# Hybrid layer: two attentions, a gated recurrence, gated feed-forward and final norm

A Trainium2 kernel in Tile, and a series of changes to it. Each change is traced through the code, then its result is given.

The kernel runs 256 positions of width 1024 through a mixing layer and a feed-forward layer, with the weights streamed as 77 chunks through a ring of three `raw` buffers. After the first two chunks, which the opening loop splits itself, `split_to` turns each half chunk into an F32R high part on the scalar engine and a low part on the vector engine, and `mm3` adds three matmul products in one of four `psA` banks. Attention scores, the recurrence, the mixing layer's `norm_split` calls and `diff_final` are registered with `at` under a chunk position and written by `side(pos)` after that chunk, in the order of registration. Each tag of the `big` pool is a single slot that the tiles of that tag use in turn, a later tile waiting until every access to the earlier one is done. Tile derives all semaphores from the order in which the code writes and reads the tiles.

## The inputs

The reference program's inputs, by name, type and shape:

~~~text
x: float32 [1, 256, 1024]
norm_mix_g: float32 [1, 1024]
w_in: float32 [1, 1024, 8192]
b_gate: float32 [1, 3072]
rg_conv_w: float32 [1, 4, 1024]
rg_conv_b: float32 [1, 1024]
rg_w_a: float32 [1, 16, 64, 64]
rg_b_a: float32 [1, 1024]
rg_w_x: float32 [1, 16, 64, 64]
rg_b_x: float32 [1, 1024]
rg_lambda: float32 [1, 1024]
diff_lq1: float32 [1, 64]
diff_lk1: float32 [1, 64]
diff_lq2: float32 [1, 64]
diff_lk2: float32 [1, 64]
diff_subln_g: float32 [1, 128]
w_branch_a: float32 [1, 512, 1024]
w_branch_b: float32 [1, 1024, 1024]
w_branch_c: float32 [1, 512, 1024]
w_out: float32 [1, 1024, 1024]
norm_ffn_g: float32 [1, 1024]
ffn_up: float32 [1, 1024, 5632]
ffn_conv_w: float32 [1, 3, 5632]
ffn_conv_b: float32 [1, 5632]
ffn_down: float32 [1, 2816, 1024]
final_norm_g: float32 [1024]
~~~

## The kernel

This version passes the check below.

~~~python
from contextlib import ExitStack
import concourse.bass as bass
import concourse.tile as tile
from concourse import mybir
from concourse.masks import make_identity
from concourse._compat import with_exitstack
F32 = mybir.dt.float32
F32R = mybir.dt.float32r
AF = mybir.ActivationFunctionType
ALU = mybir.AluOpType
P = 128
S = 256
D = 1024
KD = D // P
DFF = 2816
NFF = DFF // P
CH = 2048
HC = CH // 2
RAW_BUFS = 3
W_BUFS = 4
WARM = 8
EPS = 1e-6
BIG = 1e36
W_IN_OFF = dict(qa=0, ka=512, va=1024, qc=1536, kc=2048, vc=2560, rx=3072, rg=4096,
                g0=5120, g1=6144, g2=7168)
ORDER = [(_n, _i) for _n, _c in (("rx", 4), ("qa", 2), ("ka", 2), ("va", 2), ("qc", 2), ("kc", 2), ("vc", 2),
                                 ("g0", 4), ("ba", 2), ("g2", 4), ("bc", 2), ("rg", 4), ("g1", 4), ("bb", 4),
                                 ("wo", 4)) for _i in range(_c)]
FFN_ORDER = []
for _j in range(NFF // 2 + 2):
    if _j < NFF // 2:
        FFN_ORDER += [("up", 2 * _j), ("up", 2 * _j + 1)]
    if _j >= 2:
        FFN_ORDER += [("dn", _j - 2)]
ORDER = ORDER + FFN_ORDER
NCHUNK = len(ORDER)
PC = {}
_n = 0
for _name, _w in (("lam", 8), ("cw", 32), ("cb", 8), ("ba", 8), ("bx", 8), ("bg", 24),
                  ("sub", 1), ("gffn", 8), ("fw", 3 * 44), ("fb", 44)):
    PC[_name] = _n
    _n += _w
NPC = _n
@with_exitstack
def hybrid_trunk(ctx: ExitStack, tc: tile.TileContext, x, wts, par, rgw, lqk, gf, out):
    nc = tc.nc
    V, A, G, T = nc.vector, nc.scalar, nc.gpsimd, nc.tensor
    const = ctx.enter_context(tc.tile_pool(name="const", bufs=1))
    big = ctx.enter_context(tc.tile_pool(name="big", bufs=1))
    rawp = ctx.enter_context(tc.tile_pool(name="rawp", bufs=RAW_BUFS))
    wsp = ctx.enter_context(tc.tile_pool(name="wsp", bufs=W_BUFS))
    work = ctx.enter_context(tc.tile_pool(name="work", bufs=2))
    psA = ctx.enter_context(tc.tile_pool(name="psA", bufs=4, space=bass.MemoryType.PSUM))
    psB = ctx.enter_context(tc.tile_pool(name="psB", bufs=4, space=bass.MemoryType.PSUM))
    def mm_bank(name):
        return psA.tile([P, 512], F32, name=name, tag="mm")
    def at_bank(name):
        return psB.tile([P, 512], F32, name=name, tag="at")
    raws, his, los = {}, {}, {}
    state = {"load": 0, "split": 0}
    def load_to(n):
        while state["load"] < min(n, NCHUNK):
            i = state["load"]
            raws[i] = rawp.tile([P, CH], F32, name=f"raw{i}", tag="raw")
            nc.sync.dma_start(raws[i], wts[i])
            state["load"] += 1
    def split_to(n):
        while state["split"] < min(n, 2 * NCHUNK):
            i = state["split"]
            raw = raws[i // 2][:, (i % 2) * HC:(i % 2 + 1) * HC]
            his[i] = wsp.tile([P, HC], F32R, name=f"whi{i}", tag="whi")
            los[i] = wsp.tile([P, HC], F32R, name=f"wlo{i}", tag="wlo")
            A.activation(his[i], raw, AF.Copy)
            V.tensor_tensor(los[i], raw, his[i].bitcast(F32), ALU.subtract)
            state["split"] += 1
    def half(i, e, name):
        assert ORDER[i][0] == name, (i, ORDER[i], name)
        load_to(i + RAW_BUFS)
        split_to(2 * i + e + W_BUFS)
        return his.pop(2 * i + e), los.pop(2 * i + e)
    def mm3(ps, wh, wl, ah, al, start, stop, **kw):
        T.matmul(ps, lhsT=wh, rhs=ah, start=start, stop=False, **kw)
        T.matmul(ps, lhsT=wh, rhs=al, start=False, stop=False, **kw)
        T.matmul(ps, lhsT=wl, rhs=ah, start=False, stop=stop, **kw)
    xg_in = big.tile([P, KD * S + KD], F32, name="xg_in", tag="s0")
    xt = xg_in[:, KD:].rearrange("p (k s) -> p k s", k=KD)
    gmix = xg_in[:, 0:KD]
    raws[0] = rawp.tile([P, CH], F32, name="raw0", tag="raw")
    raws[1] = rawp.tile([P, CH], F32, name="raw1", tag="raw")
    state["load"] = 2
    nc.sync.dma_start(raws[0][:, 0:256], wts[0, :, 0:256])
    lo = 0
    for k, n in ((0, 1), (1, 1), (2, 2), (4, 2), (6, 2)):
        hi = KD + (k + n) * S
        nc.sync.dma_start(xg_in[:, lo:hi], x[:, lo:hi])
        lo = hi
        c0 = (k % 4) * 512
        if k == 0:
            nc.sync.dma_start(raws[0][:, 256:512], wts[0, :, 256:512])
        else:
            nc.sync.dma_start(raws[k // 4][:, c0:c0 + 512 * n], wts[k // 4, :, c0:c0 + 512 * n])
    par_s = const.tile([P, NPC], F32, name="par_s")
    nc.sync.dma_start(par_s, par)
    load_to(RAW_BUFS)
    rgw_s = big.tile([P, 16, P], F32, name="rgw_s", tag="s10")
    lqk_s = const.tile([P, 4, 64], F32, name="lqk_s")
    nc.sync.dma_start(lqk_s, bass.AP(tensor=lqk.tensor, offset=lqk.offset, ap=[[0, P], [64, 4], [1, 64]]))
    def pc(name, j, n=1):
        return par_s[:, PC[name] + j:PC[name] + j + n]
    ones = const.tile([P, P], F32, name="ones")
    V.memset(ones, 1.0)
    warm = at_bank("warm")
    for _ in range(WARM):
        T.matmul(warm[:, 0:P], lhsT=ones, rhs=ones, start=True, stop=True)
    eps_s = const.tile([P, 1], F32, name="eps_s")
    V.memset(eps_s, EPS)
    ident = const.tile([P, P], F32, name="ident")
    make_identity(nc, ident)
    dist = const.tile([P, S], F32, name="dist")
    qsc = const.tile([P, 4], F32, name="qsc")
    for h in range(8):
        G.memset(qsc[64 * (h % 2):64 * (h % 2) + 64, h // 2:h // 2 + 1], -0.125 * 2.0 ** (h + 1))
    xgh = big.tile([P, KD, S], F32R, name="xgh", tag="s1")
    xgl = big.tile([P, KD, S], F32R, name="xgl", tag="s2")
    def scaled_split(hi, lo, src, gain, ks):
        for k in ks:
            A.activation(hi[:, k, :], src[:, k, :], AF.Copy, scale=gain[:, k:k + 1])
            V.scalar_tensor_tensor(lo[:, k, :], src[:, k, :], gain[:, k:k + 1], hi[:, k, :].bitcast(F32),
                                   op0=ALU.mult, op1=ALU.subtract)
    def newton(y, m, t, r, ss_ap, scale):
        A.activation(y, ss_ap, AF.Abs_reciprocal_sqrt, bias=eps_s, scale=scale)
        V.tensor_scalar(m, ss_ap, -0.5 * scale, -0.5 * EPS, op0=ALU.mult, op1=ALU.add)
        V.tensor_tensor(t, y, y, ALU.mult)
        V.tensor_tensor(t, m, t, ALU.mult)
        V.scalar_tensor_tensor(r, t, 1.5, y, op0=ALU.add, op1=ALU.mult)
    def rstd_of(ss_ap, n, scale, name):
        m = work.tile([P, n], F32, name=name + "m", tag="nt_m", bufs=1)
        y = work.tile([P, n], F32, name=name + "y", tag="nt_y", bufs=1)
        t = work.tile([P, n], F32, name=name + "t", tag="nt_t", bufs=1)
        r = work.tile([P, n], F32, name=name + "r", tag="rstd", bufs=1)
        newton(y, m, t, r, ss_ap, scale)
        return r
    def sumsq_bcast(sq, k, src, name, later=False):
        A.activation(sq[:, k:k + 2, :], src[:, k:k + 2, :], AF.Square)
        if k:
            (G if k < 6 else V).tensor_tensor(sq[:, 0:2, :], sq[:, 0:2, :], sq[:, k:k + 2, :], ALU.add)
        if k == 6 and not later:
            return sumsq_mm(sq, name)
    def sumsq_mm(sq, name):
        ps = at_bank(name + "ss")
        T.matmul(ps[:, :S], lhsT=ones, rhs=sq[:, 0, :], start=True, stop=False)
        return ps[:, :S], T.matmul(ps[:, :S], lhsT=ones, rhs=sq[:, 1, :], start=False, stop=True)
    rx_banks = [mm_bank(f"rxb{b}") for b in range(2)]
    for k in range(KD):
        scaled_split(xgh, xgl, xt, gmix, [k])
        if k % 2 == 0:
            his[k // 2] = wsp.tile([P, HC], F32R, name=f"whi{k // 2}", tag="whi")
            los[k // 2] = wsp.tile([P, HC], F32R, name=f"wlo{k // 2}", tag="wlo")
        wh = his[k // 2][:, (k % 2) * 512:(k % 2 + 1) * 512]
        wl = los[k // 2][:, (k % 2) * 512:(k % 2 + 1) * 512]
        raw = raws[k // 4][:, (k % 4) * 512:(k % 4 + 1) * 512]
        for c in (slice(0, 256), slice(256, 512)) if k == 0 else (slice(0, 512),):
            A.activation(wh[:, c], raw[:, c], AF.Copy)
            V.tensor_tensor(wl[:, c], raw[:, c], wh[:, c].bitcast(F32), ALU.subtract)
        for t in range(4):
            mm3(rx_banks[t // 2][:, (t % 2) * S:(t % 2 + 1) * S], wh[:, t * P:(t + 1) * P], wl[:, t * P:(t + 1) * P],
                xgh[:, k, :], xgl[:, k, :], start=(k == 0 and t % 2 == 0), stop=(k == KD - 1 and t % 2 == 1),
                skip_group_check=True)
    state["split"] = 4
    load_to(4)
    split_to(6)
    sq1 = big.tile([P, KD, S], F32, name="sq1", tag="s7")
    for k in range(0, KD, 2):
        ss1 = sumsq_bcast(sq1, k, xt, "n1")
    ss1, ss1_mm = ss1
    rstd1 = rstd_of(ss1, S, 1.0 / D, "n1")
    gffn = pc("gffn", 0, 8)
    G.iota(dist, pattern=[[-1, S]], base=P, channel_multiplier=1, allow_small_or_imprecise_dtypes=True)
    G.affine_select(out=dist, in_=dist, pattern=[[-1, S]], compare_op=ALU.is_ge, fill=BIG, base=P,
                    channel_multiplier=1)
    def T_chunk(i, name, ah, al, evac, nk=KD, kouter=False):
        nt = HC // (nk * P)
        ps = None
        if kouter:
            hv = [half(i, e, name) for e in range(2)]
            ps = mm_bank(f"mm{i}")
            for k in range(KD):
                for t in range(2):
                    w = slice(k * P, (k + 1) * P)
                    mm3(ps[:, t * S:(t + 1) * S], hv[t][0][:, w], hv[t][1][:, w], ah[:, k, :], al[:, k, :],
                        start=(k == 0 and t == 0), stop=(k == KD - 1 and t == 1), skip_group_check=True)
            evac(ps, ORDER[i][1] * 2)
            return
        for e in range(2):
            wh, wl = half(i, e, name)
            wh4 = wh.rearrange("p (t k c) -> p t k c", k=nk, c=P)
            wl4 = wl.rearrange("p (t k c) -> p t k c", k=nk, c=P)
            for t in range(nt):
                o = (e * nt + t) % 2
                if o == 0:
                    ps = mm_bank(f"mm{i}_{e}{t}")
                for k in range(nk):
                    mm3(ps[:, o * S:(o + 1) * S], wh4[:, t, k, :], wl4[:, t, k, :],
                        ah[:, k, :], al[:, k, :], start=(k == 0), stop=(k == nk - 1))
                if o == 1:
                    evac(ps, ORDER[i][1] * 2 * nt + e * nt + t - 1)
    SP = S + 3
    rx = big.tile([P, KD, SP], F32, name="rx", tag="s5")
    G.memset(rx[:, :, 0:3], 0.0)
    def rx_evac(ps, t):
        V.tensor_tensor(rx[:, t:t + 2, 3:], ps.rearrange("p (t s) -> p t s", t=2),
                        rstd1[:, None, :].to_broadcast([P, 2, S]), ALU.mult)
    hh = big.tile([P, KD, S], F32R, name="hh", tag="s3")
    hl = big.tile([P, KD, S], F32R, name="hl", tag="s4")
    hf = big.tile([P, KD, S], F32, name="hf", tag="s6")
    def norm_split(hf, hh, hl, src, gain, rstd, k):
        for j in (k, k + 1):
            V.scalar_tensor_tensor(hf[:, j, :], src[:, j, :], gain[:, j:j + 1], rstd, op0=ALU.mult, op1=ALU.mult)
        s = slice(k, k + 2)
        A.activation(hh[:, s, :], hf[:, s, :], AF.Copy)
        V.tensor_tensor(hl[:, s, :], hf[:, s, :], hh[:, s, :].bitcast(F32), ALU.subtract)
    rx_evac(rx_banks[0], 0)
    rx_evac(rx_banks[1], 2)
    pos = 2
    for c in range(2):
        with tc.issue_after(ss1_mm.ins):
            T_chunk(pos, "rx", xgh, xgl, rx_evac)
        pos += 1
    load_to(7)
    nc.sync.dma_start(rgw_s, rgw)
    sm = const.tile([P, 12, 8], F32, name="sm")
    lam_c = pc("lam", 0, 8)
    A.activation(sm[:, 0], lam_c, AF.Abs)
    A.activation(sm[:, 1], sm[:, 0], AF.Exp, scale=-1.0)
    G.tensor_scalar(sm[:, 2], sm[:, 1], 2.0, None, op0=ALU.add)
    V.reciprocal(sm[:, 3], sm[:, 2])
    G.tensor_tensor(sm[:, 4], sm[:, 1], sm[:, 3], ALU.mult)
    G.tensor_tensor(sm[:, 5], sm[:, 4], sm[:, 4], ALU.mult)
    G.tensor_scalar(sm[:, 6], sm[:, 5], 1.0 / 17, 1.0 / 15, op0=ALU.mult, op1=ALU.add)
    for n in (13, 11, 9, 7, 5, 3, 1):
        G.tensor_tensor(sm[:, 6], sm[:, 6], sm[:, 5], ALU.mult)
        G.tensor_scalar(sm[:, 6], sm[:, 6], 1.0 / n, None, op0=ALU.add)
    G.tensor_tensor(sm[:, 6], sm[:, 6], sm[:, 4], ALU.mult)
    G.tensor_scalar(sm[:, 7], lam_c, -1.0, 0.0, op0=ALU.mult, op1=ALU.max)
    G.tensor_scalar(sm[:, 6], sm[:, 6], 2.0, None, op0=ALU.mult)
    G.tensor_tensor(sm[:, 8], sm[:, 6], sm[:, 7], ALU.add)
    G.tensor_scalar(sm[:, 9], sm[:, 8], 2.0, None, op0=ALU.mult)
    G.tensor_scalar(sm[:, 10], sm[:, 8], -4.0, None, op0=ALU.mult)
    hb = const.tile([P, 40], F32, name="hb")
    G.tensor_scalar(hb, par_s[:, PC["ba"]:PC["ba"] + 40], 0.5, None, op0=ALU.mult)
    lsc = work.tile([P, 4, 64], F32, name="lsc", tag="nt_t", bufs=1)
    lam_s = const.tile([P, 6], F32, name="lam_s")
    for m in range(2):
        V.tensor_tensor(lsc[:, m], lqk_s[:, 2 * m], lqk_s[:, 2 * m + 1], ALU.mult)
        V.tensor_reduce(lam_s[:, m:m + 1], lsc[:, m], mybir.AxisListType.X, ALU.add)
    A.activation(lam_s[:, 2:4], lam_s[:, 0:2], AF.Exp)
    V.scalar_tensor_tensor(lam_s[:, 4:5], lam_s[:, 2:3], 0.8 - 0.6, lam_s[:, 3:4], op0=ALU.add, op1=ALU.subtract)
    V.tensor_scalar(lam_s[:, 5:6], pc("sub", 0), 1.0 - (0.8 - 0.6), None, op0=ALU.mult)
    xr = big.tile([P, KD, S], F32, name="xr", tag="s6")
    tr = big.tile([P, KD, S], F32, name="tr", tag="s7")
    ti = big.tile([P, KD, S], F32, name="ti", tag="s9")
    def conv_tile(t):
        A.activation(xr[:, t, :], rx[:, t, 3:], AF.Identity, bias=pc("cb", t), scale=pc("cw", 24 + t))
        for j in range(3):
            V.scalar_tensor_tensor(xr[:, t, :], rx[:, t, j:j + S], pc("cw", 8 * j + t), xr[:, t, :],
                                   op0=ALU.mult, op1=ALU.add)
    def rg_gate(t):
        ps = at_bank(f"rgg{t}")
        T.matmul(ps[:, 0:S], lhsT=rgw_s[:, t, :], rhs=xr[:, t, :], start=True, stop=True)
        T.matmul(ps[:, S:], lhsT=rgw_s[:, 8 + t, :], rhs=xr[:, t, :], start=True, stop=True)
        A.activation(tr[:, t, :], ps[:, 0:S], AF.Tanh, bias=hb[:, t:t + 1], scale=0.5)
        A.activation(ti[:, t, :], ps[:, S:], AF.Tanh, bias=hb[:, 8 + t:9 + t], scale=0.5)
    t2 = big.tile([P, KD, S], F32, name="t2", tag="s2")
    u0 = big.tile([P, KD, S], F32, name="u0", tag="s0")
    nu = big.tile([P, KD, S], F32, name="nu", tag="s1")
    def rg_a(t):
        A.activation(t2[:, t, :], tr[:, t, :], AF.Tanh, bias=sm[:, 9, t:t + 1], scale=sm[:, 9, t:t + 1])
        A.activation(u0[:, t, :], tr[:, t, :], AF.Exp, bias=sm[:, 10, t:t + 1], scale=sm[:, 10, t:t + 1])
    def rg_b(s):
        V.tensor_scalar(u0[:, s], u0[:, s], 0.5, 0.5, op0=ALU.mult, op1=ALU.add)
        V.scalar_tensor_tensor(nu[:, s], t2[:, s], 1.0, u0[:, s], op0=ALU.add, op1=ALU.mult)
        V.scalar_tensor_tensor(nu[:, s], nu[:, s], 2.0, u0[:, s], op0=ALU.subtract, op1=ALU.mult)
        V.scalar_tensor_tensor(u0[:, s], t2[:, s], 1.0, nu[:, s], op0=ALU.subtract, op1=ALU.mult)
        V.scalar_tensor_tensor(ti[:, s], ti[:, s], 1.0, xr[:, s], op0=ALU.add, op1=ALU.mult)
        V.tensor_tensor(ti[:, s], ti[:, s], nu[:, s], ALU.mult)
    def rg_c():
        A.activation(t2, t2, AF.Sqrt)
    def rg_d(s):
        V.tensor_tensor(ti[:, s], ti[:, s], t2[:, s], ALU.mult)
        for t in range(s.start, s.stop):
            V.tensor_tensor_scan(tr[:, t, :], u0[:, t, :], ti[:, t, :], 0.0, ALU.mult, ALU.add)
    qk = big.tile([P, 8, S], F32R, name="qka", tag="q0")
    va = big.tile([P, 2, 512], F32, name="va", tag="q2")
    vc = big.tile([P, 2, 512], F32, name="vc", tag="q5")
    qkf = big.tile([P, 8, S], F32, name="qkf", tag="s7")
    att = {}
    for n, tq, tk, t1, t2_ in (("a", None, None, "s0", "s9"), ("c", "q6", "q7", "s1", "s2")):
        att[n] = dict(
            qh=qk[:, 0:4, :] if n == "a" else big.tile([P, 4, S], F32R, name="qh" + n, tag=tq),
            kl=qk[:, 4:8, :] if n == "a" else big.tile([P, 4, S], F32R, name="kl" + n, tag=tk),
            ql=big.tile([P, 4, S], F32R, name="ql" + n, tag="q3"),
            kh=big.tile([P, 4, S], F32R, name="kh" + n, tag="q4"),
            QS=big.tile([P, 8, S], F32R, name="QS" + n, tag=t1),
            KS=big.tile([P, 8, S], F32R, name="KS" + n, tag=t2_))
    def two(ps):
        return ps.rearrange("p (t s) -> p t s", t=2)
    def stack(dst, row, src):
        for o in range(2):
            nc.sync.dma_start(dst[row:row + 64, o::2, :].bitcast(F32), src[64 * o:64 * o + 64, :, :].bitcast(F32))
    def qk_raw(what):
        hi, lo, f = (att["a"]["qh"], att["a"]["ql"], qkf[:, 0:4, :]) if what == "q" else \
            (att["a"]["kh"], att["a"]["kl"], qkf[:, 4:8, :])
        def g(ps, t):
            p = slice(t, t + 2)
            if what == "q":
                for e in range(2):
                    V.scalar_tensor_tensor(f[:, t + e, :], ps[:, e * S:(e + 1) * S], qsc[:, t + e:t + e + 1], rstd1,
                                           op0=ALU.mult, op1=ALU.mult)
            else:
                V.tensor_tensor(f[:, p, :], two(ps), rstd1[:, None, :].to_broadcast([P, 2, S]), ALU.mult)
            A.activation(hi[:, p, :], f[:, p, :], AF.Copy)
            V.tensor_tensor(lo[:, p, :], f[:, p, :], hi[:, p, :].bitcast(F32), ALU.subtract)
        return g
    def qc_evac(ps, t):
        hi, lo = att["c"]["qh"], att["c"]["ql"]
        for e in range(2):
            sc = -0.125 * 4.0 ** (t + e + 1)
            A.activation(hi[:, t + e, :], ps[:, e * S:(e + 1) * S], AF.Copy, scale=sc)
            V.scalar_tensor_tensor(lo[:, t + e, :], ps[:, e * S:(e + 1) * S], sc, hi[:, t + e, :].bitcast(F32),
                                   op0=ALU.mult, op1=ALU.subtract)
    def kc_evac(ps, t):
        hi, lo = att["c"]["kh"], att["c"]["kl"]
        p = slice(t, t + 2)
        A.activation(hi[:, p, :], two(ps), AF.Copy)
        V.tensor_tensor(lo[:, p, :], two(ps), hi[:, p, :].bitcast(F32), ALU.subtract)
    def stack_q(n):
        stack(att[n]["QS"], 0, att[n]["qh"])
        stack(att[n]["QS"], 64, att[n]["ql"])
    def stack_k(n):
        stack(att[n]["KS"], 0, att[n]["kh"])
        stack(att[n]["KS"], 64, att[n]["kh"])
    def v_chunks(i, name, dst):
        banks = [mm_bank(f"{name}{s}") for s in range(2)]
        for q in range(4):
            wh, wl = half(i + q // 2, q % 2, name)
            wh3 = wh.rearrange("p (k c) -> p k c", c=512)
            wl3 = wl.rearrange("p (k c) -> p k c", c=512)
            for kk in range(2):
                k = 2 * q + kk
                for s in range(2):
                    hs, ls = hh[:, k, s * P:(s + 1) * P], hl[:, k, s * P:(s + 1) * P]
                    T.matmul(banks[s], lhsT=hs, rhs=wh3[:, kk], start=(k == 0), stop=False)
                    T.matmul(banks[s], lhsT=hs, rhs=wl3[:, kk], start=False, stop=False)
                    T.matmul(banks[s], lhsT=ls, rhs=wh3[:, kk], start=False, stop=(k == 7))
        for s in range(2):
            A.activation(dst[:, s, :], banks[s], AF.Copy)
    def att_scores(n, u, sl, st, name):
        t, o = u // 2, 64 * (u % 2)
        d = att[n]
        ps = at_bank(name + "s")
        for j in range(2):
            o_ = ps[:, j * S:(j + 1) * S]
            T.matmul(o_, lhsT=d["QS"][:, u, j * P:(j + 1) * P], rhs=d["KS"][:, u, :], start=True, stop=False)
            T.matmul(o_, lhsT=d["qh"][o:o + 64, t, j * P:(j + 1) * P], rhs=d["kl"][o:o + 64, t, :], start=False,
                     stop=True)
        mn = work.tile([P, 6], F32, name=name + "mn", tag="mn", bufs=8)
        pr = work.tile([P, 384], F32, name=name + "p", tag="pr", bufs=5)
        for j, (a, b, na) in enumerate(((0, P, P), (P, P + S, 0))):
            V.tensor_tensor_reduce(out=pr[:, a:b], in0=ps[:, j * S:j * S + b - a], in1=dist[:, na:na + b - a], scale=2.0 ** -sl,
                                   scalar=3e38, op0=ALU.add, op1=ALU.min, accum_out=mn[:, j:j + 1])
        for j, (a, b) in enumerate(((0, P), (P, P + S))):
            A.activation(pr[:, a:b], pr[:, a:b], AF.Exp, bias=mn[:, j:j + 1], scale=-1.0,
                         accum_out=mn[:, 2 + j:3 + j])
        V.reciprocal(mn[:, 4:6], mn[:, 2:4])
        st[name] = (pr, mn)
    def moba_norm(st, name):
        pr, mn = st[name]
        V.tensor_scalar(pr[:, 0:P], pr[:, 0:P], mn[:, 4:5], None, op0=ALU.mult)
        V.tensor_scalar(pr[:, P:], pr[:, P:], mn[:, 5:6], None, op0=ALU.mult)
    def diff_norm(st, n0, n1):
        p0, m0 = st[n0]
        p1, m1 = st[n1]
        V.tensor_scalar(m1[:, 4:6], m1[:, 4:6], lam_s[:, 4:5], None, op0=ALU.mult)
        for j, (a, b) in enumerate(((0, P), (P, P + S))):
            V.tensor_scalar(p1[:, a:b], p1[:, a:b], m1[:, 4 + j:5 + j], None, op0=ALU.mult)
            V.scalar_tensor_tensor(p0[:, a:b], p0[:, a:b], m0[:, 4 + j:5 + j], p1[:, a:b],
                                   op0=ALU.mult, op1=ALU.subtract)
    def transpose_probs(st, name):
        pr, _ = st[name]
        ps = at_bank(name + "t")
        for j in range(3):
            T.transpose(ps[:, j * P:(j + 1) * P], pr[:, j * P:(j + 1) * P], ident)
        pt = work.tile([P, 384], F32, name=name + "pt", tag="pt", bufs=4)
        A.activation(pt, ps[:, 0:384], AF.Copy)
        st[name + "pt"] = pt
    def att_av(ps, v, c0, w, pt):
        T.matmul(ps, lhsT=v[:, 0, c0:c0 + w], rhs=pt[:, 0:S], start=True, stop=False)
        T.matmul(ps[:, P:S], lhsT=v[:, 1, c0:c0 + w], rhs=pt[:, S:384], start=False, stop=True)
    yah = big.tile([P, 4, S], F32R, name="yah", tag="y0")
    yal = big.tile([P, 4, S], F32R, name="yal", tag="y1")
    ych = big.tile([P, 4, S], F32R, name="ych", tag="y2")
    ycl = big.tile([P, 4, S], F32R, name="ycl", tag="y3")
    ocs = big.tile([P, 8, S], F32, name="ocs", tag="s10")
    oc, sqc = ocs[:, 0:4, :], ocs[:, 4:8, :]
    sta = {}
    def moba_pair_out(p):
        ps = at_bank(f"oa{p}")
        for e in range(2):
            h = 2 * p + e
            att_av(ps[64 * e:64 * e + 64, 0:S], va, 64 * h, 64, sta.pop(f"a{h}pt"))
        A.activation(yah[:, p, :], ps[:, 0:S], AF.Copy)
        V.tensor_tensor(yal[:, p, :], ps[:, 0:S], yah[:, p, :].bitcast(F32), ALU.subtract)
    def diff_out(h):
        ps = at_bank(f"oc{h}")
        att_av(ps[:, 0:S], vc, P * h, P, sta.pop(f"c{h}0pt"))
        A.activation(sqc[:, h, :], ps[:, 0:S], AF.Square)
        A.activation(oc[:, h, :], ps[:, 0:S], AF.Copy)
    def diff_final():
        y = big.tile([P, 4, S], F32, name="sly", tag="q2")
        m = big.tile([P, 4, S], F32, name="slm", tag="q3")
        t = big.tile([P, 4, S], F32, name="slt", tag="q4")
        for half in range(2):
            ps = at_bank(f"ssc{half}")
            s = slice(2 * half, 2 * half + 2)
            for e in range(2):
                T.matmul(ps[:, e * S:(e + 1) * S], lhsT=ones, rhs=sqc[:, 2 * half + e, :], start=True, stop=True)
            psv = ps.rearrange("p (t s) -> p t s", t=2)
            newton(y[:, s], m[:, s], t[:, s], y[:, s], psv, 1.0 / P)
        for half in range(2):
            s = slice(2 * half, 2 * half + 2)
            V.scalar_tensor_tensor(oc[:, s, :], oc[:, s, :], lam_s[:, 5:6], y[:, s], op0=ALU.mult, op1=ALU.mult)
            A.activation(ych[:, s, :], oc[:, s, :], AF.Copy)
            V.tensor_tensor(ycl[:, s, :], oc[:, s, :], ych[:, s, :].bitcast(F32), ALU.subtract)
    def rg_y(s):
        if s.start == 0:
            yb["h"] = big.tile([P, KD, S], F32R, name="ybh", tag="s1")
            yb["l"] = big.tile([P, KD, S], F32R, name="ybl", tag="s2")
        V.scalar_tensor_tensor(tr[:, s], tr[:, s], -1.0, gr[:, s], op0=ALU.mult, op1=ALU.mult)
        A.activation(yb["h"][:, s], tr[:, s], AF.Copy)
        V.tensor_tensor(yb["l"][:, s], tr[:, s], yb["h"][:, s].bitcast(F32), ALU.subtract)
    yb = {}
    sides = {}
    def at(slot, f, *a):
        sides.setdefault(slot, []).append((f, a))
    def side(slot):
        for f, a in sides.pop(slot, []):
            f(*a)
    def scores_a(h):
        att_scores("a", h, h + 1, sta, f"a{h}")
        moba_norm(sta, f"a{h}")
    def scores_c(h):
        for m in range(2):
            att_scores("c", 2 * h + m, 2 * h + 2, sta, f"c{h}{m}")
        diff_norm(sta, f"c{h}0", f"c{h}1")
    for j in range(4):
        at(4 + j, norm_split, hf, hh, hl, xt, gmix, rstd1, 2 * j)
    for t in range(8):
        at(8 + t, conv_tile, t)
        at(16 + t // 2, rg_gate, t)
        at(20 + 3 * t // 8, rg_a, t)
    at(5, stack_q, "a")
    at(7, stack_k, "a")
    at(11, stack_q, "c")
    at(13, stack_k, "c")
    for i, h in enumerate(range(8)):
        g = 10 + 3 * i // 4
        at(g, scores_a, h)
        at(g + 2, transpose_probs, sta, f"a{h}")
        if h % 2:
            at(g + 4, moba_pair_out, h // 2)
    for h in range(4):
        g = 16 + 4 * h // 3
        at(g, scores_c, h)
        at(g + 1, transpose_probs, sta, f"c{h}0")
        at(g + 3, diff_out, h)
    for j in range(4):
        s = slice(2 * j, 2 * j + 2)
        at(21 + j, rg_b, s)
        at(26 + j, rg_d, s)
        at(31 + j, rg_y, s)
    at(25, rg_c)
    at(23, diff_final)
    for c in range(2):
        T_chunk(pos, "qa", xgh, xgl, qk_raw("q")); side(pos); pos += 1
    for c in range(2):
        T_chunk(pos, "ka", xgh, xgl, qk_raw("k")); side(pos); pos += 1
    v_chunks(pos, "va", va); side(pos); side(pos + 1); pos += 2
    for c in range(2):
        T_chunk(pos, "qc", hh, hl, qc_evac); side(pos); pos += 1
    for c in range(2):
        T_chunk(pos, "kc", hh, hl, kc_evac); side(pos); pos += 1
    v_chunks(pos, "vc", vc); side(pos); side(pos + 1); pos += 2
    gt = {}
    def gate_evac(b):
        g = gt[b] = big.tile([P, KD, S], F32, name=f"g{b}", tag="s5")
        def f(ps, t):
            for e in range(2):
                A.activation(g[:, t + e, :], ps[:, e * S:(e + 1) * S], AF.Tanh,
                             bias=hb[:, 16 + 8 * b + t + e:17 + 8 * b + t + e], scale=0.5)
        return f
    ge = gate_evac(0)
    for c in range(4):
        T_chunk(pos, "g0", hh, hl, ge); side(pos); pos += 1
    mg = big.tile([P, KD, S], F32, name="mg", tag="q0")
    def br_evac(b):
        def f(ps, t):
            g = gt[b][:, t:t + 2, :]
            psv = ps.rearrange("p (t s) -> p t s", t=2)
            if b == 0:
                V.scalar_tensor_tensor(mg[:, t:t + 2, :], g, 1.0, psv, op0=ALU.add, op1=ALU.mult)
                return
            V.scalar_tensor_tensor(g, g, 1.0, psv, op0=ALU.add, op1=ALU.mult)
            V.tensor_tensor(mg[:, t:t + 2, :], mg[:, t:t + 2, :], g, ALU.add)
            if b == 1:
                A.activation(mh[:, t:t + 2, :], mg[:, t:t + 2, :], AF.Copy)
                V.tensor_tensor(ml[:, t:t + 2, :], mg[:, t:t + 2, :], mh[:, t:t + 2, :].bitcast(F32), ALU.subtract)
        return f
    for c in range(2):
        T_chunk(pos, "ba", yah, yal, br_evac(0), nk=4); side(pos); pos += 1
    ge = gate_evac(2)
    for c in range(4):
        T_chunk(pos, "g2", hh, hl, ge); side(pos); pos += 1
    for c in range(2):
        T_chunk(pos, "bc", ych, ycl, br_evac(2), nk=4); side(pos); pos += 1
    gr = big.tile([P, KD, S], F32, name="gr", tag="s6")
    def rg_evac(ps, t):
        A.activation(gr[:, t:t + 2, :], ps.rearrange("p (t s) -> p t s", t=2), AF.Gelu_apprx_tanh)
    for c in range(4):
        T_chunk(pos, "rg", hh, hl, rg_evac); side(pos); pos += 1
    ge = gate_evac(1)
    for c in range(4):
        T_chunk(pos, "g1", hh, hl, ge); side(pos); pos += 1
    mh = big.tile([P, KD, S], F32R, name="mh", tag="s9")
    ml = big.tile([P, KD, S], F32R, name="ml", tag="s7")
    for c in range(4):
        T_chunk(pos, "bb", yb["h"], yb["l"], br_evac(1)); pos += 1
    x1 = big.tile([P, KD, S], F32, name="x1", tag="s6")
    x1h = big.tile([P, KD, S], F32R, name="x1h", tag="s5")
    x1l = big.tile([P, KD, S], F32R, name="x1l", tag="s10")
    xt2 = big.tile([P, KD, S], F32, name="xt2", tag="s0")
    nc.sync.dma_start(xt2, x[:, KD:].rearrange("p (k s) -> p k s", k=KD))
    def wo_evac(ps, t):
        V.scalar_tensor_tensor(x1[:, t:t + 2, :], ps.rearrange("p (t s) -> p t s", t=2), 0.5,
                               xt2[:, t:t + 2, :], op0=ALU.mult, op1=ALU.add)
        scaled_split(x1h, x1l, x1, gffn, range(t, t + 2))
        sumsq_bcast(sq1, t, x1, "n2", later=True)
    sq1 = big.tile([P, KD, S], F32, name="sq1b", tag="s1")
    for c in range(4):
        T_chunk(pos, "wo", mh, ml, wo_evac, kouter=(c == 0)); pos += 1
    rstd2 = None
    h2f = big.tile([P, KD, S], F32, name="h2f", tag="s7")
    h2h = big.tile([P, KD, S], F32R, name="h2h", tag="s3")
    h2l = big.tile([P, KD, S], F32R, name="h2l", tag="s4")
    acts = {}
    RAW_UP = 8
    def up_evac(j, raw):
        def f(ps, _):
            src = ps
            if raw:
                src = big.tile([P, 512], F32, name=f"us{j}", tag="s1")
                V.tensor_tensor(src.rearrange("p (t s) -> p t s", t=2), ps.rearrange("p (t s) -> p t s", t=2),
                                rstd2[:, None, :].to_broadcast([P, 2, S]), ALU.mult)
            cv = big.tile([P, 2, S], F32, name=f"cv{j}", tag=f"y{j % 4}")
            for e, ch in enumerate((j, NFF + j)):
                o = e * S
                A.activation(cv[:, e, :], src[:, o:o + S], AF.Identity, bias=pc("fb", ch), scale=pc("fw", 88 + ch))
                V.scalar_tensor_tensor(cv[:, e, 1:], src[:, o:o + S - 1], pc("fw", 44 + ch), cv[:, e, 1:],
                                       op0=ALU.mult, op1=ALU.add)
                V.scalar_tensor_tensor(cv[:, e, 2:], src[:, o:o + S - 2], pc("fw", ch), cv[:, e, 2:],
                                       op0=ALU.mult, op1=ALU.add)
            A.activation(cv[:, 0, :], cv[:, 0, :], AF.Gelu_apprx_tanh)
            V.tensor_tensor(cv[:, 1, :], cv[:, 0, :], cv[:, 1, :], ALU.mult)
            if j % 2 == 0:
                acts[j // 2] = big.tile([P, 2, 2, S], F32R, name=f"act{j}", tag=f"q{2 + j // 2 % 4}")
            a_ = acts[j // 2][:, j % 2]
            A.activation(a_[:, 0, :], cv[:, 1, :], AF.Copy)
            V.tensor_tensor(a_[:, 1, :], cv[:, 1, :], a_[:, 0, :].bitcast(F32), ALU.subtract)
        return f
    x1T = big.tile([P, 2, D], F32, name="x1T", tag="s2")
    x2 = big.tile([P, 2, D], F32, name="x2", tag="s0")
    yo = big.tile([P, 2, D], F32, name="yo", tag="s9")
    sqj = big.tile([P, 2, D], F32, name="sqj", tag="s5")
    gfin = big.tile([P, D], F32, name="gfin", tag="q0")
    nc.sync.dma_start(gfin, bass.AP(tensor=gf.tensor, offset=gf.offset, ap=[[0, P], [1, D]]))
    fs = const.tile([P, 16], F32, name="fs")
    def transpose_x1(q):
        h, c = q // 2, q % 2
        ps = mm_bank(f"x1t{q}")
        for j in range(4):
            T.transpose(ps[:, j * P:(j + 1) * P], x1[:, 4 * c + j, h * P:(h + 1) * P], ident)
        A.activation(x1T[:, h, c * 512:(c + 1) * 512], ps, AF.Copy)
    def finish(h, c):
        o = slice(c * 512, (c + 1) * 512)
        f = fs[:, 8 * h:8 * h + 8]
        V.tensor_tensor(x2[:, h, o], x1T[:, h, o], dn_banks[h][c], ALU.add)
        A.activation(sqj[:, h, o], x2[:, h, o], AF.Square, accum_out=f[:, c:c + 1])
        V.tensor_tensor(yo[:, h, o], x2[:, h, o], gfin[:, o], ALU.mult)
        if c == 0:
            return
        V.tensor_scalar(f[:, 2:3], f[:, 0:1], f[:, 1:2], 1.0 / D, op0=ALU.add, op1=ALU.mult)
        A.activation(f[:, 3:4], f[:, 2:3], AF.Abs_reciprocal_sqrt, bias=eps_s)
        V.tensor_scalar(f[:, 4:5], f[:, 2:3], -0.5, -0.5 * EPS, op0=ALU.mult, op1=ALU.add)
        V.tensor_scalar(f[:, 5:6], f[:, 3:4], f[:, 3:4], f[:, 4:5], op0=ALU.mult, op1=ALU.mult)
        V.tensor_scalar(f[:, 6:7], f[:, 5:6], 1.5, f[:, 3:4], op0=ALU.add, op1=ALU.mult)
        for c in range(2):
            o = slice(c * 512, (c + 1) * 512)
            V.tensor_scalar(yo[:, h, o], yo[:, h, o], f[:, 6:7], None, op0=ALU.mult)
            nc.sync.dma_start(out[h, :, o], yo[:, h, o])
    dn_banks, hv = None, {}
    for name, idx in FFN_ORDER:
        if name == "up":
            raw = idx < RAW_UP
            if idx == 0:
                up0_evac = []
                T_chunk(pos, "up", x1h, x1l, lambda ps, t: up0_evac.append(ps), kouter=True)
                ss2, _ = sumsq_mm(sq1, "n2")
                rstd2 = rstd_of(ss2, S, 1.0 / D, "n2")
                up_evac(0, True)(up0_evac[0], 0)
                pos += 1
                continue
            T_chunk(pos, "up", x1h if raw else h2h, x1l if raw else h2l, up_evac(idx, raw))
            if RAW_UP - 5 <= idx < RAW_UP - 1:
                norm_split(h2f, h2h, h2l, x1, gffn, rstd2, 2 * (idx - RAW_UP + 5))
        else:
            if dn_banks is None:
                dn_banks = [[at_bank(f"dn{h}{c}") for c in range(2)] for h in range(2)]
            hv[idx] = [half(pos, e, "dn") for e in range(2)]
            last = NFF // 2 - 1
            if idx == last - 1:
                A.activation(sm[:, 11], acts[last][:, 1, 0, 0:8].bitcast(F32), AF.Abs_reciprocal_sqrt, bias=eps_s,
                             scale=0.0)
                pos += 1
                continue
            for h, c, i, e in ([(h, c, i, e) for h in range(2) for c in range(2) for i in (last - 1, last)
                                for e in range(2)] if idx == last else
                               [(h, c, idx, e) for e in range(2) for h in range(2) for c in range(2)]):
                o = slice(c * 512, (c + 1) * 512)
                hi, lo = acts[i][:, e, 0, h * P:(h + 1) * P], acts[i][:, e, 1, h * P:(h + 1) * P]
                ps = dn_banks[h][c]
                T.matmul(ps, lhsT=hi, rhs=hv[i][e][0][:, o], start=(i == 0 and e == 0), stop=False)
                T.matmul(ps, lhsT=hi, rhs=hv[i][e][1][:, o], start=False, stop=False)
                T.matmul(ps, lhsT=lo, rhs=hv[i][e][0][:, o], start=False, stop=(i == last and e == 1))
                if i == last and e == 1:
                    finish(h, c)
            if 2 <= idx < 6:
                transpose_x1(idx - 2)
        pos += 1
    assert pos == NCHUNK
def kernel(**inputs):
    import numpy as np
    import concourse.bacc as _bacc
    import concourse.tile as _tile
    from concourse import mybir as _mybir
    from concourse.bass_utils import run_bass_kernel_spmd as _run
    a = {k: np.asarray(v) for k, v in inputs.items()}
    f32 = a["x"].dtype
    def t_chunk(w, cols):
        kk = w.shape[0] // P
        parts = [w[:, c:c + P].reshape(kk, P, P).transpose(1, 0, 2) for c in cols]
        return np.stack(parts, axis=1).reshape(P, CH)
    w_in = a["w_in"][0]
    chunks = []
    for name, i in ORDER:
        if name in ("va", "vc"):
            w = w_in[512 * i:512 * (i + 1), W_IN_OFF[name]:W_IN_OFF[name] + 512]
            chunks.append(w.reshape(4, P, 512).transpose(1, 0, 2).reshape(P, CH))
        elif name == "rx" and i < 2:
            w = w_in[512 * i:512 * (i + 1), W_IN_OFF[name]:W_IN_OFF[name] + 512]
            chunks.append(w.reshape(4, P, 512).transpose(1, 0, 2).reshape(P, CH))
        elif name in W_IN_OFF:
            c0 = W_IN_OFF[name] + 256 * i
            chunks.append(t_chunk(w_in, [c0, c0 + P]))
        elif name in ("ba", "bc"):
            w = a["w_branch_a" if name == "ba" else "w_branch_c"][0]
            chunks.append(t_chunk(w, [512 * i + P * t for t in range(4)]))
        elif name in ("bb", "wo"):
            w = a["w_branch_b" if name == "bb" else "w_out"][0]
            chunks.append(t_chunk(w, [256 * i, 256 * i + P]))
        elif name == "up":
            chunks.append(t_chunk(a["ffn_up"][0], [P * i, DFF + P * i]))
        else:
            w = a["ffn_down"][0][256 * i:256 * (i + 1)]
            chunks.append(w.reshape(2, P, KD, P).transpose(1, 0, 2, 3).reshape(P, CH))
    wts = np.ascontiguousarray(np.stack(chunks))
    def cols(v):
        return np.asarray(v).reshape(-1, P).T
    par = np.concatenate(
        [cols(a["rg_lambda"][0]), cols(a["rg_conv_w"][0]), cols(a["rg_conv_b"][0]),
         cols(a["rg_b_a"][0]), cols(a["rg_b_x"][0]), cols(a["b_gate"][0]), cols(a["diff_subln_g"][0]),
         cols(a["norm_ffn_g"][0]), cols(a["ffn_conv_w"][0]), cols(a["ffn_conv_b"][0])],
        axis=1)
    rgw = np.zeros((P, 16, P), f32)
    for j, name in enumerate(("rg_w_a", "rg_w_x")):
        for n in range(16):
            o = 64 * (n % 2)
            rgw[o:o + 64, 8 * j + n // 2, o:o + 64] = a[name][0, n]
    lqk = np.stack([a["diff_lq1"][0], a["diff_lk1"][0], a["diff_lq2"][0], a["diff_lk2"][0]])
    xT = a["x"][0].T.reshape(KD, P, S).transpose(1, 0, 2).reshape(P, KD * S)
    xT = np.concatenate([cols(a["norm_mix_g"][0]), xT], axis=1)
    nc = _bacc.Bacc("TRN2", target_bir_lowering=False, num_devices=1)
    arrays, args = {}, []
    for name, v in (("x", xT), ("wts", wts), ("par", par), ("rgw", rgw), ("lqk", lqk), ("gf", a["final_norm_g"])):
        v = np.ascontiguousarray(v)
        arrays[f"in_{name}_dram"] = v
        args.append(nc.dram_tensor(f"in_{name}_dram", v.shape, _mybir.dt.from_np(v.dtype), kind="ExternalInput").ap())
    args.append(nc.dram_tensor("out_0_dram", (2, P, D), _mybir.dt.from_np(f32), kind="ExternalOutput").ap())
    with _tile.TileContext(nc) as tc:
        hybrid_trunk(tc, *args)
    r = _run(nc, [arrays], core_ids=[0])
    got = r.results[0]["out_0_dram"]
    return got.reshape(1, S, D)
~~~

## The check

Each version is built for the chip and then run in the instruction-level simulator with its race detector on. The run must end, and the outputs must be finite and agree with the reference within bounds. A version can fail by a data race (a PSUM bank conflict among them), a semaphore race, a deadlock, NaN or inf, wrong values, a read of memory that it has not written, or a refusal by the build. The simulator fills memory that was never written with NaN and refuses most reads of bytes that still belong to an earlier tile. Tile gives a tile its slot at its first write; tiles of one tag take their slots in the order in which the code first writes them, while other ready work may be reordered; a deadlock over slots is found when the kernel is built.

## Change 1, to the kernel above

~~~diff
--- before.py
+++ after.py
@@ -266,10 +266,24 @@
                                    op0=ALU.mult, op1=ALU.add)
     def rg_gate(t):
         ps = at_bank(f"rgg{t}")
-        T.matmul(ps[:, 0:S], lhsT=rgw_s[:, t, :], rhs=xr[:, t, :], start=True, stop=True)
-        T.matmul(ps[:, S:], lhsT=rgw_s[:, 8 + t, :], rhs=xr[:, t, :], start=True, stop=True)
+        xh, xl, wh, wl = [rgs[:, 4 * (t % 2) + i, :] for i in range(4)]
+        A.activation(xh, xr[:, t, :], AF.Copy)
+        V.tensor_tensor(xl, xr[:, t, :], xh.bitcast(F32), ALU.subtract)
+        for j in range(2):
+            c = slice(j * P, (j + 1) * P)
+            A.activation(wh[:, c], rgw_s[j][:, t, :], AF.Copy)
+            V.tensor_tensor(wl[:, c], rgw_s[j][:, t, :], wh[:, c].bitcast(F32), ALU.subtract)
+        for j in range(2):
+            mm3(ps[:, j * S:(j + 1) * S], wh[:, j * P:(j + 1) * P], wl[:, j * P:(j + 1) * P], xh, xl, start=True,
+                stop=True)
         A.activation(tr[:, t, :], ps[:, 0:S], AF.Tanh, bias=hb[:, t:t + 1], scale=0.5)
         A.activation(ti[:, t, :], ps[:, S:], AF.Tanh, bias=hb[:, 8 + t:9 + t], scale=0.5)
+    rgw_s = []
+    def load_rgw():
+        for j in range(2):
+            rgw_s.append(big.tile([P, 8, P], F32, name=f"rgw{j}", tag=f"q{3 + j}"))
+            nc.sync.dma_start(rgw_s[j], rgw[:, 8 * j:8 * j + 8, :])
+    rgs = big.tile([P, 8, S], F32R, name="rgs", tag="s0")
     t2 = big.tile([P, KD, S], F32, name="t2", tag="s2")
     u0 = big.tile([P, KD, S], F32, name="u0", tag="s0")
     nu = big.tile([P, KD, S], F32, name="nu", tag="s1")
@@ -456,8 +470,9 @@
         at(4 + j, norm_split, hf, hh, hl, xt, gmix, rstd1, 2 * j)
     for t in range(8):
         at(8 + t, conv_tile, t)
-        at(16 + t // 2, rg_gate, t)
+        at(16 + 3 * t // 4, rg_gate, t)
         at(20 + 3 * t // 8, rg_a, t)
+    at(15, load_rgw)
     at(5, stack_q, "a")
     at(7, stack_k, "a")
     at(11, stack_q, "c")
@@ -522,7 +537,7 @@
         T_chunk(pos, "g2", hh, hl, ge); side(pos); pos += 1
     for c in range(2):
         T_chunk(pos, "bc", ych, ycl, br_evac(2), nk=4); side(pos); pos += 1
-    gr = big.tile([P, KD, S], F32, name="gr", tag="s6")
+    gr = big.tile([P, KD, S], F32, name="gr", tag="s10")
     def rg_evac(ps, t):
         A.activation(gr[:, t:t + 2, :], ps.rearrange("p (t s) -> p t s", t=2), AF.Gelu_apprx_tanh)
     for c in range(4):
~~~

The change makes `rg_gate` split `xr` and the gate weights into F32R high and low parts in `rgs` (tag `s0`), loads the weights through `load_rgw` into `q3`/`q4`, re-slots `rg_gate`, and moves `gr` to `s10`. Two things are to be checked: whether `rgs` can be released to `u0` without a slot deadlock, and whether the `q3`/`q4` weight tiles follow the last reads of `ql` and `kh`.

`at(16 + 3 * t // 4, rg_gate, t)` gives the gates slots 16, 16, 17, 18, 19, 19, 20 and 21. `rgs` follows `QSa` in `s0`, whose last reader is `scores_a(7)` in slot 15. `rg_a` keeps slots 20, 20, 20, 21, 21, 21, 22, 22, and slot 20 runs `rg_a(0)` ahead of `rg_gate(6)`, so `u0` is first written in the code while two gates still have to use `rgs`. That write waits for the release of `rgs`. Gates 6 and 7 need `xr`, the weights, their slices of `tr` and `ti`, and a `psB` bank; the bank users around them are scores, transposes, `moba_pair_out` and `diff_out`. None of these reads `u0`, so both gates finish and no circle closes.

The c branch's `ql` and `kh` are last read by `stack_q` in slot 11 and `stack_k` in slot 13; `att_scores` reads `QS`, `KS`, `qh` and `kl`. `load_rgw` writes `q3` and `q4` in slot 15, before the first gate. `slm` and `slt` take them in slot 23, after gate 7. `gr` enters `s10` at chunk 28, after `diff_final` in slot 23 has read `ocs`.

Verdict: it passes the check.

Result: the version passed the check.

## Change 2, on top of change 1

~~~diff
--- before.py
+++ after.py
@@ -23,6 +23,8 @@
 BIG = 1e36
 W_IN_OFF = dict(qa=0, ka=512, va=1024, qc=1536, kc=2048, vc=2560, rx=3072, rg=4096,
                 g0=5120, g1=6144, g2=7168)
+SL = dict(norm=(4, 4), conv=(8, 8), moba=(10, 6), lag_a=(2, 4), diff=(16, 5.33), lag_c=(1, 3), gate=(17, 4), rga=(21, 3),
+          rgb=(22, 8), rgc=30, rgd=(30, 4), rgy=(32, 4), df=23)
 ORDER = [(_n, _i) for _n, _c in (("rx", 4), ("qa", 2), ("ka", 2), ("va", 2), ("qc", 2), ("kc", 2), ("vc", 2),
                                  ("g0", 4), ("ba", 2), ("g2", 4), ("bc", 2), ("rg", 4), ("g1", 4), ("bb", 4),
                                  ("wo", 4)) for _i in range(_c)]
@@ -78,6 +80,8 @@
         load_to(i + RAW_BUFS)
         split_to(2 * i + e + W_BUFS)
         return his.pop(2 * i + e), los.pop(2 * i + e)
+    def two(ap):
+        return ap.rearrange("p (t s) -> p t s", t=2)
     def mm3(ps, wh, wl, ah, al, start, stop, **kw):
         T.matmul(ps, lhsT=wh, rhs=ah, start=start, stop=False, **kw)
         T.matmul(ps, lhsT=wh, rhs=al, start=False, stop=False, **kw)
@@ -102,7 +106,6 @@
     par_s = const.tile([P, NPC], F32, name="par_s")
     nc.sync.dma_start(par_s, par)
     load_to(RAW_BUFS)
-    rgw_s = big.tile([P, 16, P], F32, name="rgw_s", tag="s10")
     lqk_s = const.tile([P, 4, 64], F32, name="lqk_s")
     nc.sync.dma_start(lqk_s, bass.AP(tensor=lqk.tensor, offset=lqk.offset, ap=[[0, P], [64, 4], [1, 64]]))
     def pc(name, j, n=1):
@@ -226,8 +229,6 @@
         with tc.issue_after(ss1_mm.ins):
             T_chunk(pos, "rx", xgh, xgl, rx_evac)
         pos += 1
-    load_to(7)
-    nc.sync.dma_start(rgw_s, rgw)
     sm = const.tile([P, 12, 8], F32, name="sm")
     lam_c = pc("lam", 0, 8)
     A.activation(sm[:, 0], lam_c, AF.Abs)
@@ -431,8 +432,8 @@
         A.activation(oc[:, h, :], ps[:, 0:S], AF.Copy)
     def diff_final():
         y = big.tile([P, 4, S], F32, name="sly", tag="q2")
-        m = big.tile([P, 4, S], F32, name="slm", tag="q3")
-        t = big.tile([P, 4, S], F32, name="slt", tag="q4")
+        m = big.tile([P, 4, S], F32, name="slm", tag="q6")
+        t = big.tile([P, 4, S], F32, name="slt", tag="q7")
         for half in range(2):
             ps = at_bank(f"ssc{half}")
             s = slice(2 * half, 2 * half + 2)
@@ -466,35 +467,40 @@
         for m in range(2):
             att_scores("c", 2 * h + m, 2 * h + 2, sta, f"c{h}{m}")
         diff_norm(sta, f"c{h}0", f"c{h}1")
+    def slot(what, i, n):
+        return SL[what][0] + int(i * SL[what][1] / n)
     for j in range(4):
-        at(4 + j, norm_split, hf, hh, hl, xt, gmix, rstd1, 2 * j)
+        at(slot("norm", j, 4), norm_split, hf, hh, hl, xt, gmix, rstd1, 2 * j)
     for t in range(8):
-        at(8 + t, conv_tile, t)
-        at(16 + 3 * t // 4, rg_gate, t)
-        at(20 + 3 * t // 8, rg_a, t)
-    at(15, load_rgw)
+        at(slot("conv", t, 8), conv_tile, t)
+    for h in range(8):
+        g = slot("moba", h, 8)
+        at(g, scores_a, h)
+        at(g + SL["lag_a"][0], transpose_probs, sta, f"a{h}")
+        if h % 2:
+            at(g + SL["lag_a"][1], moba_pair_out, h // 2)
+    for h in range(4):
+        g = slot("diff", h, 4)
+        at(g, scores_c, h)
+        at(g + SL["lag_c"][0], transpose_probs, sta, f"c{h}0")
+        at(g + SL["lag_c"][1], diff_out, h)
+    for t in range(8):
+        at(slot("gate", t, 8), rg_gate, t)
+    for t in range(8):
+        at(slot("rga", t, 8), rg_a, t)
+    for t in range(8):
+        at(slot("rgb", t, 8), rg_b, slice(t, t + 1))
+    at(SL["rgc"], rg_c)
+    for j in range(4):
+        at(slot("rgd", j, 4), rg_d, slice(2 * j, 2 * j + 2))
+    for j in range(4):
+        at(slot("rgy", j, 4), rg_y, slice(2 * j, 2 * j + 2))
+    at(SL["df"], diff_final)
+    at(14, load_rgw)
     at(5, stack_q, "a")
     at(7, stack_k, "a")
     at(11, stack_q, "c")
     at(13, stack_k, "c")
-    for i, h in enumerate(range(8)):
-        g = 10 + 3 * i // 4
-        at(g, scores_a, h)
-        at(g + 2, transpose_probs, sta, f"a{h}")
-        if h % 2:
-            at(g + 4, moba_pair_out, h // 2)
-    for h in range(4):
-        g = 16 + 4 * h // 3
-        at(g, scores_c, h)
-        at(g + 1, transpose_probs, sta, f"c{h}0")
-        at(g + 3, diff_out, h)
-    for j in range(4):
-        s = slice(2 * j, 2 * j + 2)
-        at(21 + j, rg_b, s)
-        at(26 + j, rg_d, s)
-        at(31 + j, rg_y, s)
-    at(25, rg_c)
-    at(23, diff_final)
     for c in range(2):
         T_chunk(pos, "qa", xgh, xgl, qk_raw("q")); side(pos); pos += 1
     for c in range(2):
~~~

The change drives the side-work slots from a table `SL`, drops the early `rgw_s` tile with its load and `load_to(7)`, runs `rg_b` per tile, and moves `slm`/`slt` to `q6`/`q7`. Two things are to be checked: whether `rg_a`, `rg_b`, `rg_c`, `rg_d` and `rg_y` stay in dependency order for every tile, and whether `slm`/`slt` follow the last `scores_c` reads of `q6`/`q7`.

`slot` puts `rg_gate` in slots 17 to 20, two tiles each, and `rg_a` in 21, 21, 21, 22, 22, 22, 23, 23. `rg_b` takes one tile per slot from 22 to 29, so each tile's `rg_b` follows its `rg_a`, and all eight precede `rg_c` in slot 30. `rg_d` also starts in slot 30, but `at(SL["rgc"], rg_c)` is registered before the `rgd` loop and `side` keeps that order. `rg_d` takes 30 to 33 and `rg_y` 32 to 35, two slots behind, and `gr` is complete at chunk 31. `ybl` is first written in slot 32 while `rg_d` of slot 33 still reads `t2` in `s2`; that `rg_d` needs nothing from `ybl`, so `ybl` only waits.

`scores_c` has slots 16, 17, 18 and 19, since `int(3 * 5.33 / 4)` is 3. These are the last reads of `qh` in `q6` and `kl` in `q7`. `diff_final` first writes `slm` and `slt` in slot 23. The dropped `rgw_s` tile had no reader: `rg_gate` uses the list that `load_rgw` fills in slot 14. `half` still calls `load_to(i + RAW_BUFS)`.

Verdict: it passes the check.

Result: the version passed the check.

## Change 3, on top of change 1

~~~diff
--- before.py
+++ after.py
@@ -78,6 +78,8 @@
         load_to(i + RAW_BUFS)
         split_to(2 * i + e + W_BUFS)
         return his.pop(2 * i + e), los.pop(2 * i + e)
+    def two(ap):
+        return ap.rearrange("p (t s) -> p t s", t=2)
     def mm3(ps, wh, wl, ah, al, start, stop, **kw):
         T.matmul(ps, lhsT=wh, rhs=ah, start=start, stop=False, **kw)
         T.matmul(ps, lhsT=wh, rhs=al, start=False, stop=False, **kw)
@@ -102,7 +104,6 @@
     par_s = const.tile([P, NPC], F32, name="par_s")
     nc.sync.dma_start(par_s, par)
     load_to(RAW_BUFS)
-    rgw_s = big.tile([P, 16, P], F32, name="rgw_s", tag="s10")
     lqk_s = const.tile([P, 4, 64], F32, name="lqk_s")
     nc.sync.dma_start(lqk_s, bass.AP(tensor=lqk.tensor, offset=lqk.offset, ap=[[0, P], [64, 4], [1, 64]]))
     def pc(name, j, n=1):
@@ -226,8 +227,6 @@
         with tc.issue_after(ss1_mm.ins):
             T_chunk(pos, "rx", xgh, xgl, rx_evac)
         pos += 1
-    load_to(7)
-    nc.sync.dma_start(rgw_s, rgw)
     sm = const.tile([P, 12, 8], F32, name="sm")
     lam_c = pc("lam", 0, 8)
     A.activation(sm[:, 0], lam_c, AF.Abs)
@@ -316,8 +315,6 @@
             kh=big.tile([P, 4, S], F32R, name="kh" + n, tag="q4"),
             QS=big.tile([P, 8, S], F32R, name="QS" + n, tag=t1),
             KS=big.tile([P, 8, S], F32R, name="KS" + n, tag=t2_))
-    def two(ps):
-        return ps.rearrange("p (t s) -> p t s", t=2)
     def stack(dst, row, src):
         for o in range(2):
             nc.sync.dma_start(dst[row:row + 64, o::2, :].bitcast(F32), src[64 * o:64 * o + 64, :, :].bitcast(F32))
@@ -431,8 +428,8 @@
         A.activation(oc[:, h, :], ps[:, 0:S], AF.Copy)
     def diff_final():
         y = big.tile([P, 4, S], F32, name="sly", tag="q2")
-        m = big.tile([P, 4, S], F32, name="slm", tag="q3")
-        t = big.tile([P, 4, S], F32, name="slt", tag="q4")
+        m = big.tile([P, 4, S], F32, name="slm", tag="q6")
+        t = big.tile([P, 4, S], F32, name="slt", tag="q7")
         for half in range(2):
             ps = at_bank(f"ssc{half}")
             s = slice(2 * half, 2 * half + 2)
@@ -488,12 +485,13 @@
         at(g, scores_c, h)
         at(g + 1, transpose_probs, sta, f"c{h}0")
         at(g + 3, diff_out, h)
+    for t in range(8):
+        at(21 + 3 * t // 4, rg_b, slice(t, t + 1))
     for j in range(4):
         s = slice(2 * j, 2 * j + 2)
-        at(21 + j, rg_b, s)
-        at(26 + j, rg_d, s)
+        at(28 + j, rg_d, s)
         at(31 + j, rg_y, s)
-    at(25, rg_c)
+    at(28, rg_c)
     at(23, diff_final)
     for c in range(2):
         T_chunk(pos, "qa", xgh, xgl, qk_raw("q")); side(pos); pos += 1
~~~

The change drops the early `rgw_s` tile with its load and `load_to(7)`, hoists `two`, moves `slm`/`slt` to `q6`/`q7`, registers `rg_b` per tile, and moves `rg_c` and `rg_d` later. Two things are to be checked: whether `slm`/`slt` are first written after the last `scores_c` reads of `q6`/`q7`, and whether `rg_c` takes the root of `t2` before each `rg_d` multiplies by it.

`scores_c` sits in slots `16 + 4 * h // 3`, that is 16, 17, 18 and 20, and these are the last reads of the c branch's `qh` in `q6` and `kl` in `q7`. `diff_final` is in slot 23, registered behind `diff_out(3)` of the same slot, so `slm` and `slt` are first written after those reads. This place holds.

`at` appends to a list and `side` runs that list front to back. The loop `at(28 + j, rg_d, s)` registers `rg_d(slice(0, 2))` in slot 28 at `j` 0; `at(28, rg_c)` stands after the loop. `side(28)` therefore writes the multiply `V.tensor_tensor(ti[:, s], ti[:, s], t2[:, s], ALU.mult)` for tiles 0 and 1 first, and `A.activation(t2, t2, AF.Sqrt)` second. Tile keeps that order: the root waits for the multiply's read. Tiles 0 and 1 are scaled by `t2` itself, while `rg_d` in slots 29 to 31 gets the root.

The scan carries the wrong input for channels 0 to 255 into `tr`, `rg_y` multiplies it by `gr` and splits it into `ybh` and `ybl`, and each `bb` product sums over all eight tiles. The outputs are finite, synchronised and wrong.

Verdict: it gives wrong values.

Result: the version gave wrong values.

~~~text
output 0 (1, 256, 1024): relative error 2.000e-01 (under 2e-2 is asked for); farthest at (0, 221, 940): 42.0399055480957 for 4.702754020690918
~~~
